# A change to a kernel

A Trainium2 kernel in raw Bass. Each change is traced through the code before it is run; then its result is given, and at the end why.

## The inputs

From the reference program:

~~~python
D_MODEL = 1024
BATCH = 1
SEQ = 256
DEPTH = 1
HEAD_DIM = 64
FOX_HEADS = 8
SWA_HEADS = 8
SWA_KV_HEADS = 2
SWA_GROUP = SWA_HEADS // SWA_KV_HEADS
WINDOW = 128
Q_BLOCK = 128
ROPE_THETA = 10000.0
N_GROUPS = 8
EXPERTS_PER_GROUP = 8
N_EXPERTS = N_GROUPS * EXPERTS_PER_GROUP
TOP_K = 2
D_EXPERT = D_MODEL // 2
MOE_BLOCK = 128
EPS = 1e-6
FOX_W = FOX_HEADS * HEAD_DIM
SWA_W = SWA_HEADS * HEAD_DIM
SWA_KV_W = SWA_KV_HEADS * HEAD_DIM
IN_SPLITS = (FOX_W, FOX_W, FOX_W, FOX_HEADS, SWA_W, SWA_KV_W, SWA_KV_W, D_MODEL, D_MODEL)
N_IN = sum(IN_SPLITS)
SPLIT_POINTS = tuple(int(v) for v in np.cumsum(IN_SPLITS)[:-1])
DEPTH_2 = 2
N_MIXERS = 2
N_MIX_HEADS = 12
W_MIX = N_MIX_HEADS * HEAD_DIM
N_MEM_HEADS = 4
W_MEM = N_MEM_HEADS * HEAD_DIM
N_MEM = 256
GMLP_CHUNK = 128
MOBA_BLOCK = 256
MOBA_TOPK = 3
MOBA_Q_BLOCK = 64
D_FF = int(math.ceil(8 * D_MODEL / 3 / 256) * 256)
ALPHA = (2.0 * DEPTH_2) ** 0.25
BETA = (8.0 * DEPTH_2) ** -0.25
LN_EPS = 1e-5
def setup_inputs(seed=0):
    out = dict(first_inputs(seed))
    for name, value in second_inputs(seed + 1).items():
        if name != "x":
            out[name + "_2"] = value
    return out
def setup_inputs(seed=0):
    import zlib
    import numpy as np
    out = dict(_drawn_inputs(seed))
    spreads = {}
    factors = {'b_gate': 4.441,
     'attn_sinks': 3.377,
     'b_group': 3.717,
     'b_expert': 4.104,
     'a_ln_v_g_2': 94.012,
     'a_ln_v_b_2': 94.418,
     'a_b_s_2': 9.187,
     'mem_2': 2.851,
     'w_mem_kv_2': 2.765}
    for name, (base, spread) in spreads.items():
        noise = np.random.default_rng([zlib.crc32(name.encode()), seed]).standard_normal(out[name].shape)
        drawn = base * np.exp(spread * noise) if base else spread * noise
        out[name] = __import__('jax').numpy.asarray(drawn.astype(out[name].dtype))
    for name, factor in factors.items():
        out[name] = (out[name] * factor).astype(out[name].dtype)
    return out
~~~

## The kernel

This version passes the check below. Parts that the changes do not touch are left out, as marked.

~~~python
import math
import numpy as np
import concourse.bass as bass
from concourse import mybir
F32 = mybir.dt.float32
F32R = mybir.dt.float32r
I32 = mybir.dt.int32
U32 = mybir.dt.uint32
ALU = mybir.AluOpType
ACT = mybir.ActivationFunctionType
X = mybir.AxisListType.X
P = 128
D = 1024
S = 256
# ... lines 15 to 23 left out
SLOT = 4096
# ... lines 25 to 41 left out
    def up(self, *points, by=1):
        self.n += by
        for point in points:
            self.at[point] = self.n
        return self.sem, by
    def of(self, point):
        return self.sem, self.at[point] if Signal.counted else self.at.get(point, 0)
# ... lines 49 to 52 left out
    def then_inc(self, *a):
        return self
# ... lines 55 to 61 left out
    def wait_ge(self, sem, value):
        if value > self.seen.get(sem.name, 0):
            self.seen[sem.name] = value
            if self.eng is not None:
                self.eng.wait_ge(sem, value)
# ... lines 67 to 100 left out
class Memory:
    def __init__(self, nc):
        self.nc = nc
        self.banks = [nc.alloc_psum_tensor(f"bank{i}", [P, 512], F32) for i in range(8)]
# ... lines 105 to 130 left out
        self.t, self.was = t, was
class Psum:
# ... lines 133 to 136 left out
    def take(self, key, signal, point, hold=False):
        i = self.free.pop(0)
        was = self.emptied[i]
        self.emptied[i] = (signal, point)
        if not hold:
            self.free.append(i)
        self.where[key] = i
        return Bank(self.tensors[i], was[0].of(was[1]) if was else (signal.sem, 0))
    def let(self, key):
        self.free.append(self.where[key])
# ... lines 147 to 150 left out
    def of(self, key):
        return self.tensors[self.where[key]]
# ... lines 153 to 164 left out
class Weights:
    def __init__(self, m, chunks, begin, loaded, s_hi, s_lo, s_used, split=0):
# ... lines 167 to 173 left out
    def load(self, sp, i):
        if i >= NR and i - NR >= self.split:
            sp.wait_ge(*self.s_lo.of(i - NR))
        view, src, _ = self.chunks[i]
        sp.dma_start(view(self.raw_[self.slot(i)]), src).then_inc(*self.loaded[self.slot(i)].up(i, by=16))
# ... lines 179 to 200 left out
class Stream:
    def __init__(self, m, chunks, loaded, s_hi, s_lo, s_used):
        self.raw, self.lo, self.hi = m.raw_b, m.lo_b, m.hi_b
# ... lines 204 to 206 left out
    def load(self, sp, i):
        if i >= NRAW:
            sp.wait_ge(*self.s_used.of(i - NRAW))
        view, src, _ = self.chunks[i]
        sp.dma_start(view(self.raw[i % NRAW]), src).then_inc(*self.loaded[i % NRAW].up(i, by=16))
# ... lines 212 to 236 left out
class Job:
    def __init__(self, m, name, heads, qt, nkt, rows_of, score, value, mask, ready, put, sinks=None):
        self.name, self.heads, self.qt, self.nkt, self.width = name, heads, qt, nkt, P * nkt
        self.score, self.value, self.mask, self.ready, self.put, self.sinks = score, value, mask, ready, put, sinks
# ... lines 241 to 245 left out
class Put:
    def __init__(self, first, dst, after=()):
        self.first, self.dst, self.after = first, dst, after
    def at(self, h0, nh, qt):
        return (slice(None), slice(self.first + h0 // 2, self.first + (h0 + nh) // 2), slice(qt * P, (qt + 1) * P))
def pair(t):
    return [w.rearrange("p (c s) -> p c s", s=S) for w in t]
def rows64(i):
    return slice(64 * i, 64 * i + 64)
def by_parity(n):
    return [list(range(0, n, 2)), list(range(1, n, 2))]
def memory_map(nc):
# ... lines 258 to 264 left out
    m.kvmem, m.wsT = sb("kvmem", 4 * 512), sb("wsT", 12 * P)
# ... lines 266 to 272 left out
    m.lo = [region(f"lo{i}", CHUNK, None, F32R) for i in range(NB)]
# ... lines 274 to 277 left out
    m.big = [region(f"big{i}", SLOT, at) for i, at in enumerate(big_at)]
# ... lines 279 to 305 left out
    m.rot, m.ck = m.wsT[:, 0:2 * 640], m.kvmem[:, :]
# ... lines 307 to 323 left out
    m.raw_b = [region(f"raw_b{i}", half, at) for i, at in enumerate(m.raw_b_at)]
    m.lo_b = [region(f"lo_b{i}", half, at, F32R) for i, at in enumerate(m.raw_b_at)]
    hi_at = [free_m + 2 * D, free_m, m.free + half, 0, half]
    m.hi_b = [region(f"hi_b{i}", half, at, F32R) for i, at in enumerate(hi_at)]
    m.xT = [region(f"xT{i}", half, EARLY if i == 0 else None, F32R) for i in range(2)]
    m.catT = [region(f"cat{i}", half, 4 * SLOT if i == 0 else None, F32R) for i in range(2)]
# ... lines 330 to 335 left out
    m.uT = region("uT", 6 * S, side)
    m.gb = [region(f"gb{i}", D) for i in range(2)]
    m.lvg, m.lvb = region("lvg", WM, side + 6 * S), region("lvb", WM, side + 6 * S + D)
    mix = side + 6 * S + 2 * D
    m.vg, m.vh = region("vg", 2 * WM, mix), region("vh", 2 * WM)
# ... lines 341 to 344 left out
    m.fT = [[region(f"f{i}{j}", 2 * S, mix if i + j == 0 else None, F32R) for j in range(2)] for i in range(3)]
    m.qb = region("qb", 6 * S, side)
    m.kb, m.vb = region("kb", 6 * S, mix), region("vb", 2 * WM)
# ... lines 348 to 363 left out
class Attention:
    def __init__(self, s, tag, buf, jobs, base, n_out, hold=0):
        self.jobs, self.base, self.hold = jobs, base, hold
# ... lines 367 to 372 left out
        self.end, self.n_out = base + len(self.units), n_out + len(self.out_at)
# ... lines 374 to 384 left out
    def turn_step(self, u):
        first = max(u + 3 + 2, self.hold)
        return min(first, len(self.units) + 4)
def pe_attend(pe, ps, a, ident, fill):
    for step in [*a.steps(), len(a.units) + 4]:
        if step % 2 == 0 and step < len(a.units):
            two = a.units[step:step + 2]
            bs = [ps.take(("score", a.base + step + i), *((a.s_exps if job.mask is None else a.s_masked), a.base + step + i))
                  for i, (job, _) in enumerate(two)]
            job = two[0][0]
            for j, _ in two:
                for signal, point in j.ready():
                    pe.wait_ge(*signal.of(point))
            w = job.width
            for i in range(len(two[0][1])):
                parts = [job.score(hs[i], job.qt, w) for _, hs in two]
                for k in range(len(parts[0])):
                    for b, part in zip(bs, parts):
                        pe.wait_ge(*b.was)
                        last = pe.matmul(b.t[:, i * w:(i + 1) * w], part[k][0], part[k][1],
                                         start=(k == 0), stop=(k == len(part) - 1))
            last.then_inc(*a.s_score.up(a.base + step))
        for go in fill.get(step, ()):
            go()
        if 0 <= step - 2 < len(a.units):
# ... lines 410 to 412 left out
            b = ps.take(("p", a.base + u), a.s_p_out, a.base + u)
            pe.wait_ge(*b.was)
# ... lines 415 to 418 left out
        for job, k in a.ripe(step):
            h0, nh = job.groups[k]
            n = a.out_at[job.name, k]
            b = ps.take(("o turned", n), a.s_o_lo, n)
            pe.wait_ge(*b.was)
# ... lines 424 to 427 left out
        if 0 <= step - 3 < len(a.units):
# ... lines 429 to 431 left out
            for i, h in enumerate(hs):
                k = h // PER_BANK
                n = a.out_at[job.name, k]
                if ("o", n) not in job.opened:
                    job.opened[("o", n)] = ps.take(("o", n), a.s_o_out, n, hold=True)
                    pe.wait_ge(*job.opened[("o", n)].was)
# ... lines 438 to 443 left out
            if a.last(u):
                for k in range(len(job.groups)):
                    ps.let(("o", a.out_at[job.name, k]))
def act_attend(act, ps, a, fill):
    for step in [*a.steps(), len(a.units) + 4]:
        if step % 2 == 0 and step < len(a.units):
            for u in range(step, min(step + 2, len(a.units))):
                job, hs = a.units[u]
                nh, w = len(hs), job.width
                p3 = a.p[u % 4][:, 0:nh * w].rearrange("p (h k) -> p h k", h=nh)
                src = p3
                if job.mask is None:
                    src = ps.of(("score", a.base + u))[:, 0:nh * w].rearrange("p (h k) -> p h k", h=nh)
                act.wait_ge(*a.s_peak.of(a.base + u))
                if u >= 4:
                    act.wait_ge(*a.s_p_turned.of(a.base + u - 4))
                for i, h in enumerate(hs):
                    last = act.activation(p3[:, i, :], src[:, i, :], ACT.Exp, bias=job.nm[:, h:h + 1],
                                          scale=SCALE if job.mask is None else 1.0, accum_out=job.sm[:, h:h + 1])
                if a.last(u) and job.sinks is not None:
                    act.wait_ge(*a.s_sink.of(a.base + u))
                    last = act.activation(job.rc, job.rc, ACT.Exp)
                last.then_inc(*a.s_exps.up(a.base + u))
        for go in fill.get(step, ()):
            go()
        for job, k in a.ripe(step):
            h0, nh = job.groups[k]
            n = a.out_at[job.name, k]
            h3, _ = pair(job.put.dst)
            act.wait_ge(*a.s_o_turned.of(n))
            act.copy(h3[job.put.at(h0, nh, job.qt)], ps.of(("o turned", n))[:, 0:nh * 64].rearrange(
                "p (c s) -> p c s", s=P)).then_inc(*a.s_o_hi.up(n))
def dve_attend(dve, ps, a, fill):
    for step in [*a.steps(), len(a.units) + 4]:
        if step % 2 == 0 and step < len(a.units):
            for u in range(step, min(step + 2, len(a.units))):
# ... lines 480 to 483 left out
                pick = slice(hs[0], hs[-1] + 1, hs[1] - hs[0])
# ... lines 485 to 507 left out
        for go in fill.get(step, ()):
# ... lines 509 to 527 left out
        if 0 <= step - 3 < len(a.units) and a.last(step - 3):
# ... lines 529 to 538 left out
            for k, (h0, nh) in enumerate(job.groups):
# ... lines 540 to 546 left out
class Program:
    def __init__(self, nc, T, m, s):
# ... lines 549 to 554 left out
        self.sp = Lane(nc.sync if live else None)
        self.lanes = (self.pe, self.act, self.dve, self.pool, self.sp)
        self.ps = Psum(m.banks)
# ... lines 558 to 560 left out
    def first_plan(self):
# ... lines 562 to 567 left out
        self.w_a = Weights(m, chunks, -len(chunks) % NR, s.ring_a, s["hi"], s["lo"], s["used"])
# ... lines 569 to 587 left out
        self.mix = Attention(s, "", (m.pb_a, m.ptb_a, m.osb_a), jobs, 0, 0, hold=7)
        self.mix.s_sink = s["sink"]
        self.attended = self.mix.end - 1
    def sp_first(self):
        sp, m, s, T = self.sp, self.m, self.s, self.T
# ... lines 593 to 607 left out
        for dst, src in ((m.wr3[:, :, 0:8], T["w_group"][0].rearrange("(p c) n -> p c n", c=KT)),
# ... lines 609 to 612 left out
            sp.dma_start(dst, src).then_inc(*s["router"].up("all", by=16))
# ... lines 614 to 616 left out
        def free(i):
            lo, hi = m.big_at[i], m.big_at[i] + SLOT
            n = len(self.w_a.chunks)
            for k in range(NR + 2 * NB):
                if k * CHUNK < hi and (k + 1) * CHUNK > lo:
                    if k < NR:
                        sp.wait_ge(*s["lo"].of(max(c for c in range(n) if self.w_a.slot(c) == k)))
# ... lines 624 to 635 left out
        sp.wait_ge(*s["o_turned"].of(self.mix.n_out - 1))
# ... lines 637 to 640 left out
    def pool_first(self):
# ... lines 642 to 648 left out
        pool.affine_select(out=m.ident[:, :], in_=m.ident[:, :], compare_op=ALU.not_equal, fill=1.0, base=0,
# ... lines 650 to 654 left out
        pool.affine_select(out=m.tri[:, 0:P], in_=m.tri[:, 0:P], compare_op=ALU.is_ge, fill=0.0, base=0,
                           pattern=[[1, P]], channel_multiplier=-1).then_inc(*filled())
        pool.wait_ge(*own.now())
        pool.affine_select(out=m.tri_x[:, :], in_=m.tri_x[:, :], compare_op=ALU.is_gt, fill=0.0, base=0,
                           pattern=[[1, P]], channel_multiplier=-1).then_inc(*filled())
        pool.wait_ge(*own.now())
        pool.affine_select(out=m.m_fox[:, P:], in_=m.m_fox[:, P:], compare_op=ALU.is_ge, fill=NEG, base=0,
                           pattern=[[-1, P]], channel_multiplier=1).then_inc(*filled())
        pool.wait_ge(*own.now())
        pool.affine_select(out=m.m_swa[:, P:], in_=m.m_swa[:, P:], compare_op=ALU.is_ge, fill=NEG, base=0,
                           pattern=[[-1, P]], channel_multiplier=1).then_inc(*filled())
        pool.wait_ge(*own.now())
        pool.affine_select(out=m.m_swa[:, 0:P], in_=m.m_swa[:, 0:P], compare_op=ALU.is_gt, fill=NEG, base=0,
# ... lines 668 to 682 left out
        for r in (0, 64):
# ... lines 684 to 686 left out
            pool.affine_select(out=m.ckv[r:r + 8], in_=m.ckv[r:r + 8], compare_op=ALU.not_equal, fill=1.0, base=0,
                               pattern=[[-1, 8], [0, S]], channel_multiplier=1).then_inc(*filled())
            pool.wait_ge(*own.now())
            pool.affine_select(out=self.d8[r + 32:r + 40, :], in_=self.d8[r + 32:r + 40, :],
                               compare_op=ALU.not_equal, fill=1.0, base=0, pattern=[[-1, 8]],
                               channel_multiplier=1).then_inc(*own.up("ck"))
    def across(self, w, src, name, evicted, ready):
        pe = self.pe
        wh, wl, i = w.get(pe)
        sh, sl = pair(src)
        b = self.ps.take(name, evicted, name)
        pe.wait_ge(*b.was)
        for c in range(KT):
            pe.wait_ge(*ready[0].of((ready[1], c // 2)))
            for j in range(2):
                n = slice(j * P, (j + 1) * P)
                last = pe.mm3(b.t[:, j * S:(j + 1) * S], wh[:, c, n], wl[:, c, n], sh[:, c, :], sl[:, c, :],
                              c + j == 0, c + j == KT)
        last.then_inc(*w.s_used.up(i, name))
    def down(self, w, src, name, evicted, ready):
        pe = self.pe
        wh, wl, i = w.get(pe)
        sh, sl = pair(src)
        b = self.ps.take(name, evicted, name)
        pe.wait_ge(*b.was)
        for c in range(KT):
            pe.wait_ge(*ready[0].of((ready[1], c // 2)))
            for t in range(2):
                at = slice(t * P, (t + 1) * P)
# ... lines 716 to 718 left out
    def onto(self, w, banks, src, name, emptied, ready, c0, begin, end, tag=None):
        pe = self.pe
        wh, wl, i = w.get(pe)
        sh, sl = pair(src)
        sides = [(t, h) for t in range(2) for h in range(2)]
        order = [(c, t, h) for t, h in sides for c in range(2)] if end else [(c, t, h) for c in range(2) for t, h in sides]
        for c, t, h in order:
            if len(banks) < 4:
                banks.append(self.ps.take((name, len(banks)), emptied, (name, len(banks)), hold=True))
                pe.wait_ge(*banks[-1].was)
            for signal, point in ready(c):
                pe.wait_ge(*signal.of(point))
            n, half = slice(t * P, (t + 1) * P), slice(h * 512, (h + 1) * 512)
            last = pe.mm3(banks[2 * t + h].t[:, :], sh[:, c0 + c, n], sl[:, c0 + c, n], wh[:, c, half], wl[:, c, half],
                          begin and c == 0, end and c == 1)
            if c == 1 and end:
                last.then_inc(*w.s_used.up(i, (name, 2 * t + h)))
                self.ps.let((name, 2 * t + h))
            elif (c, t, h) == order[-1]:
                last.then_inc(*w.s_used.up(i, (name, "chunk", tag)))
    def pe_first(self):
        pe, ps, m, s, w = self.pe, self.ps, self.m, self.s, self.w_a
        b = ps.take("an", s["vec"], "attn")
# ... lines 742 to 744 left out
        bs = [ps.take(("xn", c), s["hT"], ("w", c // 2)) for c in range(0, KT, 2)]
# ... lines 746 to 754 left out
        hT = (s["hT"], "lo")
        for n in ("q0", "q1"):
            self.across(w, m.hT, n, s["evicted"], hT)
        b = ps.take("vec", s["vec"], "all")
        pe.wait_ge(*b.was)
        pe.wait_ge(*s["vrow"].of("all"))
        pe.transpose(b.t[:, 0:88], m.vrow[0:88, :], m.ident[0:88, 0:88]).then_inc(*s["vec_turned"].up("all"))
        for n in ("k0", "k1"):
            self.across(w, m.hT, n, s["evicted"], hT)
# ... lines 764 to 767 left out
        for t in range(2):
            b = ps.take(("pf", t), s["evicted"], ("pf", t))
            pe.wait_ge(*b.was)
            for c in range(KT):
                at = slice(t * P, (t + 1) * P)
# ... lines 773 to 776 left out
        def gate(i):
            return lambda: self.across(w, m.hT, ("gate", i), s["evicted"], hT)
        gate(0)()
        b = ps.take("forget", s["forget"], "all")
        pe.wait_ge(*b.was)
# ... lines 782 to 791 left out
        def turn_rotated():
            for t in range(2):
                b = ps.take(("rot", t), s["rot_out"], t)
                pe.wait_ge(*b.was)
# ... lines 796 to 799 left out
            b = ps.take(("rot", "k"), s["rot_out"], "k")
            pe.wait_ge(*b.was)
# ... lines 802 to 805 left out
        def onward(k, i):
            wh, wl, chunk = w.get(pe, by_four)
            pe.wait_ge(*s["o_lo"].of(("swa1" if k else "fox1", 0)))
            for j in range(0, 4, 2):
                b = ps.take(("on", k, i, j), s["gated"], ("read", k, i, j))
                pe.wait_ge(*b.was)
                for h in range(2):
                    n = slice((j + h) * P, (j + h + 1) * P)
# ... lines 814 to 819 left out
        fill = {step: [gate(i)] for step, i in zip((0, 1, 2, 4, 6), range(3, 8))}
        fill.update({3: [turn_rotated], 13: [lambda: onward(0, 0)], 15: [lambda: onward(0, 1)]})
        pe_attend(pe, ps, self.mix, m.ident, fill)
        for i in range(2):
            onward(1, i)
        banks = []
        for c in (0, 2, 4, 6):
            self.onto(w, banks, m.mT, "x1", s["x_attended"], lambda k: [(s["mT"], (c + k) // 2)], c, c == 0, c == 6)
        bs = [ps.take(("h2", c), s["h2T"], c) for c in range(0, KT, 2)]
        for t in range(2):
            pe.wait_ge(*s["x_attended"].of(("x1", 2 * t + 1)))
            for c in range(0, KT, 2):
                pe.wait_ge(*bs[c // 2].was)
# ... lines 833 to 839 left out
        b = ps.take("logits", s["route"], "lt")
        pe.wait_ge(*b.was)
# ... lines 842 to 846 left out
        b = ps.take("logits_T", s["route"], "lg")
        pe.wait_ge(*b.was)
# ... lines 849 to 852 left out
        bs = [ps.take(("mem", c), s["memT"], c) for c in range(0, KT, 2)]
        for t in range(2):
            pe.wait_ge(*s["mem"].of("all"))
            for c in range(0, KT, 2):
                pe.wait_ge(*bs[c // 2].was)
# ... lines 858 to 865 left out
        b = ps.take("count", s["rounds"], "max", hold=True)
        pe.wait_ge(*b.was)
# ... lines 868 to 873 left out
        ps.let("count")
        self.pe_gather(0, *(s[n] for n in ("sel", "gathered", "xe", "gsel_turned", "gselT")))
    def pe_gather(self, q, s_sel, s_gathered, s_xe, s_gsel_turned, s_gselT):
        pe, ps, m = self.pe, self.ps, self.m
# ... lines 878 to 882 left out
        for k0 in (0, 4):
            b = ps.take(("xe", q, k0), s_xe, (q, k0))
            pe.wait_ge(*b.was)
# ... lines 886 to 890 left out
        b = ps.take(("gselT", q), s_gselT, q)
        pe.wait_ge(*b.was)
# ... lines 893 to 899 left out
    def act_first(self):
        act, ps, m, s, w = self.act, self.ps, self.m, self.s, self.w_a
# ... lines 902 to 916 left out
        def evict(name, dst, src):
            act.wait_ge(*s["used"].of(name))
            act.copy(dst, src).then_inc(*s["evicted"].up(name))
        at = [0]
        def split(n=NB):
            w.upper(act, at[0] + n)
            at[0] += 1
# ... lines 924 to 973 left out
        def sigmoids():
            act.wait_ge(*s["evicted"].now())
            for i in range(2):
                at_ = slice(i * 8 * S, (i + 1) * 8 * S)
                act.activation(m.gates[:, at_], m.gates[:, at_], ACT.Sigmoid).then_inc(*s["sigmoid"].up(i))
        fill = {step: [gate(i)] for step, i in zip((0, 1, 2, 4, 6), range(3, 8))}
        fill.update({3: [rotated], 9: [sigmoids], 13: [split], 15: [split]})
        act_attend(act, ps, self.mix, fill)
        for i in range(2):
            split()
            for j in (0, 2):
                at_ = slice((4 * i + j) * S, (4 * i + j + 2) * S)
                act.wait_ge(*s["gated"].of(("sum", i, j)))
                act.copy(m.mT[0][:, at_], m.gates[:, 8 * S:][:, at_]).then_inc(*s["mT_hi"].up((i, j), "all"))
# ... lines 988 to 1010 left out
    def dve_split(self, dst, gain, off, tmp, turned, s_hi, s_w, name, midway=None):
        dve, m = self.dve, self.m
        late = None
        def rest():
            g, l, w, h = late
            dve.wait_ge(*s_hi.of(g if name is None else (name, g)))
            dve.tensor_tensor(l, w, h.bitcast(F32), ALU.subtract).then_inc(
                *s_w.up(("lo", g) if name is None else (name, g)))
        for c in range(0, KT, 2):
            g = c // 2
            w = tmp[:, g % 2 * 2 * S:(g % 2 + 1) * 2 * S]
            src = turned(c)
            for i in range(2):
                of = 0.0 if off is None else m.vec[:, off + c + i:off + c + i + 1]
                last = dve.tensor_scalar(w[:, i * S:(i + 1) * S], src[:, i * S:(i + 1) * S],
                                         m.vec[:, gain + c + i:gain + c + i + 1], of, ALU.mult, ALU.add)
            last.then_inc(*s_w.up(("w", g) if name is None else (name, "w", g)))
            if late:
                rest()
# ... lines 1030 to 1033 left out
        rest()
    def dve_first(self):
        dve, ps, m, s, w = self.dve, self.ps, self.m, self.s, self.w_a
# ... lines 1037 to 1041 left out
        def turned(c):
# ... lines 1043 to 1045 left out
            if c >= 4:
                dve.wait_ge(*s["hT"].of(("lo", c // 2 - 2)))
# ... lines 1048 to 1050 left out
        def split(n=NB):
            w.lower(dve, at[0] + n)
            at[0] += 1
# ... lines 1054 to 1085 left out
        for cv in (c1v, c2v, 2 * math.pi - c1v - c2v):
            dve.wait_ge(*rope.now())
            dve.scalar_tensor_tensor(ang, rn, -cv, ang, ALU.mult, ALU.add).then_inc(*rope.up(("rest", cv)))
# ... lines 1089 to 1111 left out
        for t in range(2):
# ... lines 1113 to 1122 left out
            for at_, i, j, op in ((0, 0, 1, ALU.subtract), (32, 2, 3, ALU.add)):
                qo = rot3[:, t, 0:512].rearrange("p (g k d) -> p k g d", g=4, k=2)[:, :, :, at_:at_ + 32]
                ko = rot3[:, t, 512:640].rearrange("p (k d) -> p k d", k=2)[:, :, at_:at_ + 32]
# ... lines 1126 to 1131 left out
        def fox_part(i):
            split()
            dve.wait_ge(*s["sigmoid"].of(1))
            for j in (0, 2):
                at_ = slice((4 * i + j) * S, (4 * i + j + 2) * S)
                dve.wait_ge(*s["used"].of(("on", 0, i, j)))
                dve.tensor_tensor(m.gates[:, at_], m.gates[:, at_], ps.of(("on", 0, i, j))[:, :], ALU.mult).then_inc(
                    *s["gated"].up(("read", 0, i, j)))
# ... lines 1140 to 1142 left out
        fill = {step: [split] for step in (0, 1, 2, 4, 6)}
        fill.update({13: [lambda: fox_part(0)], 15: [lambda: fox_part(1)]})
        dve_attend(dve, ps, self.mix, fill)
        for i in range(2):
            split()
            for j in (0, 2):
                at_ = slice((4 * i + j) * S, (4 * i + j + 2) * S)
                gs = m.gates[:, 8 * S:][:, at_]
                dve.wait_ge(*s["used"].of(("on", 1, i, j)))
                dve.wait_ge(*s["gated"].of(("read", 0, 1, 2)))
                dve.tensor_tensor(gs, gs, ps.of(("on", 1, i, j))[:, :], ALU.mult).then_inc(
                    *s["gated"].up(("read", 1, i, j)))
                dve.wait_ge(*s["gated"].now())
                dve.tensor_tensor(gs, gs, m.gates[:, at_], ALU.add).then_inc(*s["gated"].up(("sum", i, j)))
                h, l = (z_[:, at_] for z_ in m.mT)
# ... lines 1158 to 1241 left out
    def load_m(self, sp, i):
        view, src = self.chunks_m[i]
        ring, k = self.s.ring_m, self.slot_m(i)
        if k < NS:
            sp.dma_start(view(self.m.big[k]), src).then_inc(*ring[k].up(i, by=16))
        else:
            for j in range(2):
                n = slice(j * SLOT // 2, (j + 1) * SLOT // 2)
                sp.dma_start(self.own[j], src[:, n]).then_inc(*ring[k].up(i, by=16))
# ... lines 1251 to 1262 left out
    def last_m(self, lo):
        for k in range(NS):
            if self.m.big_at[k] < lo + KT * S and self.m.big_at[k] + SLOT > lo:
                yield max(i for i in range(len(self.chunks_m)) if self.slot_m(i) == k)
    def dve_route(self, r):
        dve, ps, m, s, v = self.dve, self.ps, self.m, self.s, self.route
# ... lines 1269 to 1356 left out
        dve, ps, m, v = self.dve, self.ps, self.m, self.route
# ... lines 1358 to 1389 left out
        sp, s, m = self.sp, self.s, self.m
# ... lines 1391 to 1393 left out
    def pe_round(self):
        pe, ps, m, s = self.pe, self.ps, self.m, self.s
# ... lines 1396 to 1401 left out
        def combine(q):
# ... lines 1403 to 1406 left out
            for t in range(2):
                for h in range(2):
                    b = ps.take(("combine", q, t, h), s["m_x"], (q, t, h))
                    pe.wait_ge(*b.was)
                    pe.matmul(b.t[:, :], m.gselT[n][:, t * P:(t + 1) * P], m.ys[n][:, h * 512:(h + 1) * 512],
                              start=True, stop=True).then_inc(*s["m_combine"].up((q, t, h)))
        def memory(layer):
            w, i = self.get_m()
            w = w.rearrange("p (c n) -> p c n", c=KT)
            b = ps.take(("km", layer), s["m_kv_out"], ("k", layer))
            pe.wait_ge(*b.was)
# ... lines 1418 to 1422 left out
            b = ps.take(("vm", layer), s["m_kv_out"], ("v", layer))
            pe.wait_ge(*b.was)
# ... lines 1425 to 1429 left out
        for q in range(NQ):
            n = q % 2
            xe = m.xT_e[n].rearrange("p (k n) -> p k n", k=8)
            h1 = ps.take(("h1", q), s["m_silu"], q, hold=True)
            h3 = ps.take(("h3", q), s["m_gated"], q, hold=True)
            pe.wait_ge(*h1.was)
            pe.wait_ge(*h3.was)
# ... lines 1437 to 1447 left out
            ps.let(("h1", q))
            ps.let(("h3", q))
            if q + 1 < NQ:
                self.pe_gather(q + 1, *(s[k] for k in ("m_sel", "m_gathered", "m_xe", "m_gsel_turned", "m_gselT")))
            b = ps.take(("hT", q), s["m_hT"], q)
            pe.wait_ge(*b.was)
# ... lines 1454 to 1459 left out
            if q == 3:
                wsr, chunk = self.get_m()
                for i in range(0, 12, 3):
                    b = ps.take(("ws", i), s["m_ws"], i)
                    pe.wait_ge(*b.was)
# ... lines 1465 to 1467 left out
            two = [ps.take(("y", q, h), s["m_y" if q + 1 < NQ else "c_y"], (q, h)) for h in range(2)]
            for b in two:
                pe.wait_ge(*b.was)
            pe.wait_ge(*s["m_hT"].of(q))
            if q + 1 < NQ:
                each, chunk = self.get_four()
                for h, b in enumerate(two):
# ... lines 1475 to 1481 left out
            for r in range(4):
                w, i = self.get_m()
                for h, b in enumerate(two):
# ... lines 1485 to 1492 left out
        act, ps, m, s = self.act, self.ps, self.m, self.s
# ... lines 1494 to 1518 left out
        act, ps, m, s = self.act, self.ps, self.m, self.s
# ... lines 1520 to 1524 left out
    def dve_round(self):
        dve, ps, m, s = self.dve, self.ps, self.m, self.s
# ... lines 1527 to 1536 left out
        for q in range(NQ):
# ... lines 1538 to 1547 left out
            if q == 3:
                for i in range(0, 12, 3):
                    dve.wait_ge(*s["m_used"].of(("ws", i)))
                    dve.tensor_tensor(m.wsT[:, i * P:(i + 3) * P].rearrange("p (g t) -> p g t", g=3),
# ... lines 1552 to 1554 left out
    def between_rounds(self):
        nc, pe, act, dve, ps, m, s, v = self.nc, self.pe, self.act, self.dve, self.ps, self.m, self.s, self.route
# ... lines 1557 to 1562 left out
        for i, (t, h) in enumerate(((0, 0), (0, 1), (1, 0), (1, 1))):
            pe.matmul(ps.tensors[others[i]][:, :], m.gselT[q % 2][:, t * P:(t + 1) * P],
                      m.ys[q % 2][:, h * 512:(h + 1) * 512], start=True, stop=True).then_inc(*s["r_combine"].up((t, h)))
        for i, (t, h) in enumerate(((0, 0), (0, 1), (1, 0), (1, 1))):
# ... lines 1567 to 1580 left out
        self.ps = Psum(m.banks)
# ... lines 1582 to 1590 left out
    def last_plan(self):
        m, s, T = self.m, self.s, self.T
        w_fin, w_fout = T["w_ffn_in_2"], T["w_ffn_out_2"]
        self.n_f = DFF // S
        chunks = []
        for layer, (wi, order) in enumerate(((T["a_w_in_2"][0], (3, 4, 5, 6, 0, 1, 2)),
# ... lines 1597 to 1599 left out
            up = [[cols(w_fin[layer], S * i), cols(w_fin[layer], DFF + S * i)] for i in range(self.n_f)]
            down = [rows(w_fout[layer], 2 * i) for i in range(self.n_f)]
            chunks += up[0] + up[1]
            for i in range(2, self.n_f):
                chunks += up[i] + ([down[i - 2]] if i < self.n_f - 1 else [])
            chunks += down[-3:]
        self.w_b = Stream(m, chunks, s.ring_b, s["hi_b"], s["lo_b"], s["used_b"])
        self.begin_ffn = (11, 11 + 3 * self.n_f + 14)
        qm3 = m.qmT.rearrange("p (c s) -> p c s", s=S)
        self.vg3, self.vh3, self.vb3 = (w.rearrange("p (t n) -> p t n", t=2) for w in (m.vg, m.vh, m.vb))
        qb3, kb3 = (w.rearrange("p (c s) -> p c s", s=S) for w in (m.qb, m.kb))
        def mem_jobs(layer):
# ... lines 1612 to 1615 left out
            return [Job(m, f"mem{layer}{qt}", 4, qt, 2, by_parity(4), score,
                        lambda h, kt: vm3[:, kt, h * 64:h * 64 + 64], None, lambda: [(s["evicted_b"], ("qm", layer))],
                        Put(6, m.catT)) for qt in range(2)]
        def moba_jobs(i):
# ... lines 1620 to 1624 left out
            return [Job(m, f"moba{i}{qt}", 4, qt, qt + 1, by_parity(4), score, value,
                        m.m_fox[:, P:] if qt == 0 else m.m_fox[:, :], lambda: [(s["evicted_b"], ("k", 1, i))],
                        Put(2 * i, m.catT)) for qt in range(2)]
        buf = (m.pb_b, m.ptb_b, m.osb_b)
        self.mem0 = Attention(s, "_b", buf, mem_jobs(0), 0, 0)
        jobs = mem_jobs(1) + [j for i in range(3) for j in moba_jobs(i)]
        self.moba = Attention(s, "_b", buf, jobs, self.mem0.end, self.mem0.n_out)
    def sp_last(self):
        sp, m, s, T, w = self.sp, self.m, self.s, self.T, self.w_b
# ... lines 1634 to 1641 left out
        for dst, src in ((m.lvg, T["a_ln_v_g_2"][0]), (m.lvb, T["a_ln_v_b_2"][0])):
            sp.dma_start(dst, src.partition_broadcast(P)).then_inc(*s["lv"].up("all", by=16))
# ... lines 1644 to 1652 left out
        for i in range(NRAW, len(w.chunks)):
            w.load(sp, i)
            if i in gains:
                n, gain, bias = gains[i]
                if n == 1:
                    sp.wait_ge(*s["vh"].of(1))
# ... lines 1659 to 1662 left out
        for j, (t, h) in enumerate(((0, 0), (0, 1), (1, 0), (1, 1))):
            n = slice(h * 512, (h + 1) * 512)
# ... lines 1665 to 1668 left out
    def pe_last(self):
        pe, ps, m, s, w = self.pe, self.ps, self.m, self.s, self.w_b
        def turn(n, t):
            for h in range(2):
                b = ps.take(("z", n, t, h), s["xT"], (n, t, h))
                pe.wait_ge(*s["x_b"].of((n, t, h)))
                pe.wait_ge(*b.was)
                for i in range(4):
                    last = pe.transpose(b.t[:, i * P:(i + 1) * P],
                                        m.x3[:, t, (4 * h + i) * P:(4 * h + i + 1) * P], m.ident[:, :])
                last.then_inc(*s["z_turned"].up((n, t, h)))
        xh, xl = pair(m.xT)
        def rows_tile(b, wh, wl, n, t, midway=None):
            at = slice(t * P, (t + 1) * P)
# ... lines 1683 to 1689 left out
        def lead(n, three):
            got = []
            for k, (name, evicted) in enumerate(three):
                wh, wl, i = w.get(pe, s["lo_first"] if n + k == 0 else None)
                b = ps.take(name, evicted, name, hold=True)
                pe.wait_ge(*b.was)
                rows_tile(b.t, wh, wl, n, 0, (lambda: turn(n, 1)) if k == 2 else
                          (lambda: pe.wait_ge(*w.s_lo.of(0))) if n + k == 0 else None)
                got.append((name, b.t, wh, wl, i))
            for name, b, wh, wl, i in got:
                rows_tile(b, wh, wl, n, 1).then_inc(*s["used_b"].up(i, name))
                ps.let(name)
        def by_rows_(name, evicted, n):
            wh, wl, i = w.get(pe)
            b = ps.take(name, evicted, name)
            pe.wait_ge(*b.was)
            rows_tile(b.t, wh, wl, n, 0)
            rows_tile(b.t, wh, wl, n, 1).then_inc(*s["used_b"].up(i, name))
        def across(name, evicted, n):
            wh, wl, i = w.get(pe)
            b = ps.take(name, evicted, name)
            pe.wait_ge(*b.was)
            pe.wait_ge(*s["xT"].of((n, 1, 1)))
            for c in range(KT):
                for j in range(2):
                    k, at = slice(j * P, (j + 1) * P), slice(j * S, (j + 1) * S)
                    last = pe.mm3(b.t[:, at], wh[:, c, k], wl[:, c, k], xh[:, c, :], xl[:, c, :], c + j == 0, c + j == KT)
            last.then_inc(*s["used_b"].up(i, name))
        def onto_tile(wl_, banks, src, name, c0, t, begin, end, ready):
            wh, wl = wl_
            sh, sl = src
            order = [(c, h) for h in range(2) for c in range(2)] if end else [(c, h) for c in range(2) for h in range(2)]
            at = slice(t * P, (t + 1) * P)
            for c, h in order:
                k = 2 * t + h
                if k not in banks:
                    b = ps.take((name, k), s["z"], (name, k), hold=True)
                    pe.wait_ge(*b.was)
                    banks[k] = b.t[:, :]
                for signal, point in ready(c0 + c, t):
                    pe.wait_ge(*signal.of(point))
                half = slice(h * 512, (h + 1) * 512)
                last = pe.mm3(banks[k], sh[:, c0 + c, at], sl[:, c0 + c, at], wh[:, c, half], wl[:, c, half],
                              begin and c == 0, end and c == 1)
                if end and c == 1:
                    ps.let((name, k))
                    if h == 0:
                        last.then_inc(*s["used_b"].up((name, k)))
            return last
        def onto(banks, src, name, c0, begin, ready):
            wh, wl, i = w.get(pe)
            onto_tile((wh, wl), banks, src, name, c0, 0, begin, False, ready)
# ... lines 1742 to 1761 stand in the diff
            pe.wait_ge(*s["f"].of(("u", layer, i)))
            for j in range(2):
                for t in range(2):
                    last = pe.transpose(b.t[:, j * S + t * P:j * S + (t + 1) * P],
                                        m.sg[i][:, t * S + j * P:t * S + (j + 1) * P], m.ident[:, :])
            last.then_inc(*s["f_turned"].up((layer, i)))
        def ffn(layer):
            n, name, banks = 2 * layer + 1, ("ffn", layer), {}
            lead(n, [(("g", layer, 0), s["silu"]), (("u", layer, 0), s["f"]), (("g", layer, 1), s["silu"])])
            by_rows_(("u", layer, 1), s["f"], n)
            def part(i):
                return pair(m.fT[i % 3]), 0, lambda c, t: [(s["f_lo"], (layer, i))]
            turn_f(layer, 0)
            for i in range(2, self.n_f):
                across(("g", layer, i), s["silu"], n)
                if i == 2:
                    turn_f(layer, 1)
                across(("u", layer, i), s["f"], n)
# ... lines 1780 to 1786 stand in the diff
                b = ps.take(("c", t, h), s["c_x"], (t, h))
                pe.wait_ge(*b.was)
                pe.wait_ge(*s["c_y"].of((q, h)))
                pe.wait_ge(*s["m_gselT"].of(q))
                pe.matmul(b.t[:, :], m.gselT[q % 2][:, t * P:(t + 1) * P], m.ys[q % 2][:, h * 512:(h + 1) * 512],
                          start=True, stop=True).then_inc(*s["c_out"].up((t, h)))
        turn(0, 0)
# ... lines 1794 to 1816 stand in the diff
        banks1 = {}
        def outs(c, t):
# ... lines 1819 to 1827 stand in the diff
        at = [0]
        def split(n=NH):
            w.upper(act, at[0] + n)
            at[0] += 1
        def split_x(n, t, halves=(0, 1)):
            for h in halves:
                act.wait_ge(*s["z_turned"].of((n, t, h)))
                act.copy(pair(m.xT)[0][:, 4 * h:4 * h + 4, t * P:(t + 1) * P],
                         ps.of(("z", n, t, h))[:, :].rearrange("p (c s) -> p c s", c=4)).then_inc(
                             *s["xT_hi"].up((n, t, h)))
        def evict(name, dst, tiles=False):
            src = ps.of(name)[:, :]
            act.wait_ge(*s["used_b"].of(name))
            act.copy(dst, src.rearrange("p (t n) -> p t n", t=2) if tiles else src).then_inc(*s["evicted_b"].up(name))
        def silu(layer, i):
            act.wait_ge(*s["used_b"].of(("g", layer, i)))
# ... lines 1844 to 1853 left out
        def ffn(layer):
# ... lines 1855 to 1859 left out
            for i in range(2, self.n_f):
# ... lines 1861 to 1866 left out
                if i < self.n_f - 1:
# ... lines 1868 to 1897 left out
        root_x(0)
        squares(1)
        split_x(0, 0, (0,))
        root_x(1)
        split_x(0, 0, (1,))
        w.upper(act, 3)
        split_x(0, 1)
        def root_v(t):
            r1 = m.tiny(f"r1_v{t}")
            act.wait_ge(*s["gmlp"].of(("var", t)))
            act.activation(r1, r1, ACT.Sqrt).then_inc(*s["root"].up(("v", t)))
        for i in range(3):
            split()
# ... lines 1911 to 1928 stand in the diff
            act.copy(m.catT[0][:, at_], m.vg[:, at_]).then_inc(*s["mix_hi"].up(i))
        split()
        self.act_warm(ACT.Sqrt)
        norm(1)
        ffn(0)
        norm(2)
        def heads(name, i):
            dst = {"q": m.qb, "k": m.kb}
            split()
            evict((name, 1, i), dst[name][:, 2 * i * S:(2 * i + 2) * S])
        for i in range(3):
            split()
            evict(("v", 1, i), self.vb3[:, :, i * S:(i + 1) * S], True)
        split()
        evict(("qm", 1), m.qmT)
        fill = {4 * i + 2 * k: [lambda i=i, name=name: heads(name, i)] for i in range(3) for k, name in enumerate("qk")}
        fill[13] = [split]
        act_attend(act, ps, self.moba, fill)
# ... lines 1947 to 1951 left out
    def dve_last(self):
        dve, ps, m, s, w = self.dve, self.ps, self.m, self.s, self.w_b
        at = [0]
        def split(n=NH):
            w.lower(dve, at[0] + n)
            at[0] += 1
        def lower_x(n, t, halves=(0, 1)):
            for h in halves:
                blocks = slice(4 * h, 4 * h + 4), slice(t * P, (t + 1) * P)
# ... lines 1961 to 1966 left out
        def normed(n, t, name):
            stat = s["stat"]
            st, ag, r1, r2 = (m.tiny(f"{k}_{n}{t}", c) for k, c in (("st", 12), ("ag", 2), ("r1", 1), ("r2", 1)))
            for h in range(2):
                zs, xs = m.z3[:, t, h * 512:(h + 1) * 512], m.x3[:, t, h * 512:(h + 1) * 512]
                dve.wait_ge(*s["used_b"].of((name, 2 * t + h)))
# ... lines 1973 to 1986 left out
            for h in range(2):
                k = slice(h * 512, (h + 1) * 512)
# ... lines 1989 to 1993 left out
        def times(layer, i):
            dve.wait_ge(*s["used_b"].of(("u", layer, i)))
# ... lines 1996 to 1998 left out
        def lower_f(layer, i):
            src = ps.of(("ft", layer, i))[:, :] if i < 2 else m.sg[i % 2]
            dve.wait_ge(*s["f_hi"].of((layer, i)))
            dve.tensor_tensor(m.fT[i % 3][1], src, m.fT[i % 3][0].bitcast(F32), ALU.subtract).then_inc(
                *s["f_lo"].up((layer, i)))
        def ffn(layer):
# ... lines 2005 to 2009 left out
            for i in range(2, self.n_f):
# ... lines 2011 to 2016 left out
                if i < self.n_f - 1:
# ... lines 2018 to 2062 left out
        def normed_v(t):
            st, ag, r1, r2 = (m.tiny(f"{k}_v{t}", n) for k, n in (("st", 18), ("ag", 2), ("r1", 1), ("r2", 1)))
            for h in range(3):
                dve.wait_ge(*s["gelu"].of(("v", 0, h)))
# ... lines 2067 to 2069 left out
            dve.bn_aggr(ag, st).then_inc(*own.up(("mean", t)))
            dve.wait_ge(*own.now())
            dve.tensor_scalar(r1, ag[:, 1:2], LN_EPS, None, ALU.add).then_inc(*own.up(("var", t)))
            dve.wait_ge(*s["root"].of(("v", t)))
            dve.reciprocal(r2, r1).then_inc(*own.up(("scale", t)))
            dve.wait_ge(*own.now())
            dve.wait_ge(*s["lv"].of("all"))
            dve.scalar_tensor_tensor(self.vh3[:, t, :], self.vg3[:, t, :], ag[:, 0:1], m.lvg, ALU.subtract,
                                     ALU.mult).then_inc(*own.up(("gain", t)))
            dve.wait_ge(*own.now())
            dve.scalar_tensor_tensor(self.vh3[:, t, :], self.vh3[:, t, :], r2, m.lvb, ALU.mult, ALU.add).then_inc(
                *s["vh"].up(t))
        for _ in range(3):
            split()
# ... lines 2084 to 2090 stand in the diff
        for i in range(0, 12, 4):
            b4 = ps.of(("sp", i))[:, :].rearrange("p (c t s) -> p c t s", c=2, t=2)
            at_ = slice((i // 2) * S, (i // 2 + 2) * S)
            v = m.vg[:, at_]
            bias = m.bsb[:, i // 2 * P:(i // 2 + 2) * P].rearrange("p (c s) -> p c s", c=2)
            dve.wait_ge(*s["spatial"].of(i))
            for c in range(2):
                last = dve.tensor_tensor(v[:, c * S:(c + 1) * S].rearrange("p (t s) -> p t s", t=2), b4[:, c],
                                         bias[:, c:c + 1, :].broadcast_to([P, 2, P]), ALU.add)
            last.then_inc(*mixed.up(("read", i)))
            dve.wait_ge(*mixed.now())
            dve.wait_ge(*s["gelu"].of(("uT", i // 4)))
            dve.tensor_tensor(v, v, m.uT[:, at_], ALU.mult).then_inc(*mixed.up(("product", i)))
            dve.wait_ge(*s["mix_hi"].of(i))
            dve.tensor_tensor(m.catT[1][:, at_], v, m.catT[0][:, at_].bitcast(F32), ALU.subtract).then_inc(
                *mixed.up(("lo", i // 4)))
        split()
        norm(1, ("mix", 0))
# ... lines 2109 to 2112 left out
        fill = {2 * k: [split] for k in range(6)}
        fill[13] = [split]
        dve_attend(dve, ps, self.moba, fill)
        norm(3, ("mix", 1))
# ... lines 2117 to 2189 left out
~~~

## The check

Each version is built for the chip and then run in the instruction-level simulator with its race detector on. The run must end, and the outputs must be finite and agree with the reference within bounds. A version can fail by a data race, a semaphore race, a deadlock, NaN or inf, wrong values, a read of memory that it has not written, or a refusal by the build. The simulator fills memory that was never written with NaN and refuses most reads of bytes that still belong to an earlier tile. The race detector takes semaphore waits and drains, with what follows from them, as order. Queue order serves between TensorE's matmuls and transposes, except in the row-tile case below; on another engine it does not order a compute instruction's write after an earlier compute instruction's read, whatever the distance. It also counts as data races, when nothing orders them, two engines on one PSUM bank and 32-partition quadrant, reads included; two matmuls from different row tiles of one tiling mode into one bank and quadrant; and two Pool instructions in which different Q7 cores both read or both write the same 16 partitions, the cores being counted from each operand's start partition. A wait on an engine's compute instruction covers its earlier compute instructions. Most reads of SBUF or PSUM bytes last written under another tensor's name are refused, padding included.

## Change 1, to the kernel above

~~~diff
--- before.py
+++ after.py
@@ -1742,20 +1742,25 @@
             onto_tile((wh, wl), banks, src, name, c0, 1, begin, False, ready).then_inc(*s["used_b"].up(i))
         def tail(n, banks, name, parts):
             got = []
-            for k, (src, c0, ready) in enumerate(parts):
+            def first():
+                src, c0, ready = parts[len(got)]
                 wh, wl, i = w.get(pe)
-                end = k == len(parts) - 1
+                end = len(got) == len(parts) - 1
                 last = onto_tile((wh, wl), banks, src, name, c0, 0, False, end, ready)
                 if end:
                     last.then_inc(*s["used_b"].up((name, 1)))
                 got.append(((wh, wl), i))
-            for k, (src, c0, ready) in enumerate(parts):
-                wl_, i = got[k]
-                end = k == len(parts) - 1
-                onto_tile(wl_, banks, src, name, c0, 1, False, end, ready).then_inc(
-                    *s["used_b"].up(i, *([(name, 3)] if end else [])))
-                if k == 1 and n < 4:
-                    turn(n, 0)
+            def rest():
+                while len(got) < len(parts):
+                    first()
+                for k, (src, c0, ready) in enumerate(parts):
+                    wl_, i = got[k]
+                    end = k == len(parts) - 1
+                    onto_tile(wl_, banks, src, name, c0, 1, False, end, ready).then_inc(
+                        *s["used_b"].up(i, *([(name, 3)] if end else [])))
+                    if k == 1 and n < 4:
+                        turn(n, 0)
+            return first, rest
         def turn_f(layer, i):
             b = ps.take(("ft", layer, i), s["f_lo"], (layer, i))
             pe.wait_ge(*b.was)
@@ -1780,7 +1785,7 @@
                 if i < self.n_f - 1:
                     src, _, ready = part(i - 2)
                     onto(banks, src, name, 0, i == 2, ready)
-            tail(n + 1, banks, name, [part(i) for i in range(self.n_f - 3, self.n_f)])
+            tail(n + 1, banks, name, [part(i) for i in range(self.n_f - 3, self.n_f)])[1]()
         q = NQ - 1
         for t in range(2):
             for h in range(2):
@@ -1794,23 +1799,25 @@
         ev = s["evicted_b"]
         lead(0, [(("v", 0, i), s["gelu"]) for i in range(3)])
         across(("qm", 0), ev, 0)
-        fill = {2 * i: [lambda i=i: across(("uT", i), ev, 0)] for i in range(3)}
+        across(("uT", 0), ev, 0)
+        def spatial():
+            for i in range(0, 12, 4):
+                b = ps.take(("sp", i), s["mixed"], ("read", i))
+                pe.wait_ge(*b.was)
+                b4 = b.t[:, :].rearrange("p (c t s) -> p c t s", c=2, t=2)
+                for t in range(2):
+                    pe.wait_ge(*s["vh"].of(t))
+                    for c in range(2):
+                        for k in range(2):
+                            h = i + 2 * c + k
+                            last = pe.matmul(b4[64 * k:64 * k + 64, c, t, :], self.vh3[:, t, h * 64:h * 64 + 64],
+                                             m.wsT[:, h * P:(h + 1) * P], start=True, stop=True)
+                last.then_inc(*s["spatial"].up(i))
+        fill = {0: [lambda: across(("uT", 1), ev, 0)], 2: [lambda: across(("uT", 2), ev, 0)], 4: [spatial]}
         pe_attend(pe, ps, self.mem0, m.ident, fill)
-        for i in range(0, 12, 4):
-            b = ps.take(("sp", i), s["mixed"], ("read", i))
-            pe.wait_ge(*b.was)
-            b4 = b.t[:, :].rearrange("p (c t s) -> p c t s", c=2, t=2)
-            for t in range(2):
-                pe.wait_ge(*s["vh"].of(t))
-                for c in range(2):
-                    for k in range(2):
-                        h = i + 2 * c + k
-                        last = pe.matmul(b4[64 * k:64 * k + 64, c, t, :], self.vh3[:, t, h * 64:h * 64 + 64],
-                                         m.wsT[:, h * P:(h + 1) * P], start=True, stop=True)
-            last.then_inc(*s["spatial"].up(i))
         banks, cat = {}, pair(m.catT)
         onto(banks, cat, ("mix", 0), 6, True, lambda c, t: [(s["o_lo_b"], ("mem01", 0))])
-        tail(1, banks, ("mix", 0), [(cat, c0, lambda c, t: [(s["mixed"], ("lo", c // 2))]) for c0 in (0, 2, 4)])
+        tail(1, banks, ("mix", 0), [(cat, c0, lambda c, t: [(s["mixed"], ("lo", c // 2))]) for c0 in (0, 2, 4)])[1]()
         ffn(0)
         lead(2, [(("v", 1, i), ev) for i in range(3)])
         across(("qm", 1), ev, 2)
@@ -1819,9 +1826,10 @@
             return [(s["o_lo_b"], (f"moba{c // 2}{t}" if c < 6 else f"mem1{t}", 0))]
         fill = {4 * i + 2 * k: [lambda i=i, name=name: across((name, 1, i), ev, 2)]
                 for i in range(3) for k, name in enumerate("qk")}
-        fill[13] = [lambda: onto(banks1, cat, ("mix", 1), 6, True, outs)]
+        first, rest = tail(3, banks1, ("mix", 1), [(cat, c0, outs) for c0 in (0, 2, 4)])
+        fill.update({13: [lambda: onto(banks1, cat, ("mix", 1), 6, True, outs)], 16: [first], 19: [first]})
         pe_attend(pe, ps, self.moba, m.ident, fill)
-        tail(3, banks1, ("mix", 1), [(cat, c0, outs) for c0 in (0, 2, 4)])
+        rest()
         ffn(1)
     def act_last(self):
         act, ps, m, s, w = self.act, self.ps, self.m, self.s, self.w_b
@@ -1911,18 +1919,20 @@
             act.wait_ge(*s["used_b"].of(("v", 0, i)))
             act.activation(self.vg3[:, :, i * S:(i + 1) * S], ps.of(("v", 0, i))[:, :].rearrange("p (t n) -> p t n", t=2),
                            ACT.Gelu_apprx_tanh).then_inc(*s["gelu"].up(("v", 0, i)))
-        for t in range(2):
-            root_v(t)
+        root_v(0)
         split()
         evict(("qm", 0), m.qmT)
+        root_v(1)
         def u_part(i):
             split()
             evict(("uT", i), m.uT[:, 2 * i * S:(2 * i + 2) * S])
-        act_attend(act, ps, self.mem0, {2 * i: [lambda i=i: u_part(i)] for i in range(3)})
-        for i in range(3):
-            at_ = slice(2 * i * S, (2 * i + 2) * S)
-            act.wait_ge(*s["evicted_b"].of(("uT", i)))
-            act.activation(m.uT[:, at_], m.uT[:, at_], ACT.Gelu_apprx_tanh).then_inc(*s["gelu"].up(("uT", i)))
+        def gelu_u():
+            for i in range(3):
+                at_ = slice(2 * i * S, (2 * i + 2) * S)
+                act.wait_ge(*s["evicted_b"].of(("uT", i)))
+                act.activation(m.uT[:, at_], m.uT[:, at_], ACT.Gelu_apprx_tanh).then_inc(*s["gelu"].up(("uT", i)))
+        u_part(0)
+        act_attend(act, ps, self.mem0, {0: [lambda: u_part(1)], 2: [lambda: u_part(2)], 3: [gelu_u]})
         for i in range(0, 12, 4):
             at_ = slice((i // 2) * S, (i // 2 + 2) * S)
             act.wait_ge(*s["mixed"].of(("product", i)))
@@ -2084,7 +2094,8 @@
         for t in range(2):
             normed_v(t)
         split()
-        dve_attend(dve, ps, self.mem0, {2 * i: [split] for i in range(3)})
+        split()
+        dve_attend(dve, ps, self.mem0, {0: [split], 2: [split]})
         mixed = s["mixed"]
         dve.wait_ge(*s["bs"].of("all"))
         dve.wait_ge(*s["vh"].now())
~~~

### Trace

1. The hunks, in order.
- `tail` becomes `first`/`rest` closures over `got`; same calls to `w.get`, `onto_tile`, `turn`.
- `ffn` calls `tail(...)[1]()`.
- PE, mem0: `across(("uT",0))` moves before `pe_attend`; uT1 at step 0, uT2 at step 2; the `sp` matmuls (three `ps.take`, waits on `vh`, increments of `spatial`) move to step 4.
- PE, moba: `first` at steps 16 and 19, `rest()` afterwards; touches `w.get`, `banks1`, `o_lo_b`.
- ACT: `root_v(1)` moves behind `evict(("qm",0))`; `u_part` 0 before attention, 1 and 2 at steps 0 and 2; `gelu_u` at step 3.
- DVE: one more `split()` before `dve_attend(mem0)`, fills at 0 and 2. No DVE or ACT fill changes for moba.

2. Is `rest()` alone equal to the old `tail`? It runs `first()` until `len(got) == len(parts)`, with `end` true for the third part, then the old second loop. The instruction sequence for `ffn` and `("mix",0)` is identical.

3. Step numbering. `by_parity(4)` gives two units per job. mem0 has 2 jobs, so 4 units; moba has 2 + 6 jobs, so 16 units. The loop runs `[*a.steps(), len(a.units) + 4]`: step 8 is last for mem0, step 20 for moba. The body of `steps()` is left out; the value stage `0 <= step - 3 < len(a.units)` needs steps up to 18, so step 16 runs. `turn_step(u)` is `min(u + 5, len + 4)` with `hold=0`. Last units of moba jobs are 1, 3, ..., 15, so outputs ripen at steps 6, 8, 10, 12, 14, 16, 18, 20 for mem10, mem11, moba00, moba01, moba10, moba11, moba20, moba21. The body of `ripe` is left out. If step 19 is skipped, `rest()` makes the call.

4. mem0 chunk counts. PE takes qm, uT0, then uT1 at step 0, uT2 at step 2. ACT: `split()` before qm, in `u_part(0)`, at step 0, at step 2: four, as before. DVE: two before, then steps 0 and 2: four. Each engine moved its split one place earlier in line with the PE, so alignment holds.

5. `root_v(1)` behind `evict(("qm",0))`: a cycle? DVE `normed_v(1)` waits `root ("v",1)`; ACT first waits `used_b ("qm",0)`; PE's `across(("qm",0))` needs the lower half of the qm chunk. `split` calls `w.lower(dve, at[0] + n)` with `n=NH`, a lookahead; the three splits before `normed_v` therefore reach NH chunks ahead. In ACT, `w.upper(act, 3)` precedes, and v0, v1, v2, qm are chunks 0 to 3, which suggests chunk 3 is split early. NH and the bodies of `upper`/`lower` are left out; with any lookahead of two or more, qm is lowered before `normed_v`. `across` also waits `xT (0,1,1)`, which DVE must produce before `normed_v`, since `lead` needs it for tile 1 of v and `normed_v` waits on `gelu ("v",0,h)`.

6. `spatial` at step 4 of mem0: bank supply. `take` pops `free[0]` and re-appends unless held. Sequence from step 0: score0, score1, uT1; step 2: score2, score3, uT2, p0; step 3: p1, o(mem00, held); step 4: sp0, sp4, sp8, p2; step 5: p3, o(mem01, held); step 6: o turned 0; step 8: o turned 1. Label the queue at step 0 as A..H. score0=A, score1=B, uT1=C, score2=D, score3=E, uT2=F, p0=G, p1=H, o0=A (held; queue B..H), sp0=B, sp4=C, sp8=D, p2=E. Unit 1's value stage at step 4 lets A: queue F, G, H, B, C, D, E, A. Step 5: p3=F, o1=G held. Step 6: o turned 0 = H; G let: queue B, C, D, E, A, F, H, G. Step 8: o turned 1 = B.

7. B's `was` is `(mixed, ("read", 0))`. PE waits on it before the transposes of o turned 1. DVE raises `("read",0)` only after `dve_attend(mem0)` returns. Does `dve_attend` itself need o turned 1? The take is `ps.take(("o turned", n), a.s_o_lo, n)`, so the bank is emptied by `s_o_lo`; ACT writes only the hi half (`s_o_hi`), and every lo half in the printed code is a DVE subtract. `dve_attend` loops over the same steps, including `len(a.units) + 4` = 8; lines 509 to 527, left out, sit where ACT has its `ripe` block. If DVE lowers o turned 1 at step 8, it waits on PE's `s_o_turned`, while PE waits on `mixed ("read",0)`, which DVE issues later: a cycle.

8. Recheck of the queue assumptions. A..H assumes eight free banks at step 0: `lead` lets its three held banks, `across` and `turn` do not hold, so all eight are free; the labels are relative. `PER_BANK` is left out; 4 heads × 64 columns = 256 fit one bank, and `outs` waits only on group 0, so one o bank per job. Lines 410 to 443 show one take for p and one per group for o.

9. Recheck of the ripe steps. For mem0, last units 1 and 3: `turn_step(1)` = 6, `turn_step(3)` = min(8, 8) = 8. Order inside step 6: no p (step − 2 = 4 is out of range), ripe takes first, then the value stage lets G. Queue before step 5: F, G, H, B, C, D, E, A. p3 pops F, appends: G, H, B, C, D, E, A, F. o1 pops G, held: H, B, C, D, E, A, F. o turned 0 pops H. The head is then B. Step 7 takes nothing. Step 8 pops B = sp0. If `o` for unit 0 and `p` differ in order by one, the head lands on another sp bank (C or D) or the count shifts; one bank fewer taken between sp0 and o turned 1 would avoid it, and the printed takes are p2, p3, o1, o turned 0: with seven other banks ahead, count them: after sp0 goes to the tail, six free banks precede it (A held): C, D, E, F, G, H are taken by sp4, sp8, p2, p3, o1, o turned 0. The seventh take is B. The count confirms step 6 whatever step the last turn runs in.

10. Can DVE escape the cycle? PE after attention waits `o_lo_b ("mem01",0)` in `onto`. The printed DVE code after `dve_attend` holds no lowering of `catT` block 6; it goes to the `sp` reads. So `s_o_lo` for mem01 rises inside `dve_attend`, from data that needs PE's transposes into B. ACT likewise blocks at `s_o_turned.of(n)`. DVE never reaches `mixed.up(("read", 0))`.

11. Earlier faults? sp0 in B waits on score1's emptying, sp4 on `evicted ("uT",1)`, sp8 on score2: all met by step 2 work. `vh` is raised before `dve_attend`. `gelu_u` waits on its own evictions; the `uT` region differs from `vh`. No race precedes.

12. moba fills, briefly. `first` at step 16 needs moba00 lowered (step 10), at 19 moba10 (step 14); four banks held from step 13 as before, no new takes. Chunk supply rests on NH, left out. This code lies beyond the stall.

13. Forecast. The certain fault is the cycle of steps 7 to 10: PE's `pe.wait_ge(*b.was)` for o turned 1 waits on `mixed ("read",0)`, issued by DVE after an attention pass that needs that transpose. It holds on every schedule and should stop the run as a deadlock.

Verdict before the run: it deadlocks (chance of passing: 6 in 100).

### Result

The version deadlocked.

~~~text
DeadlockException: Deadlock detected!
simulate(): machine quiescent with 12 timeline(s) still parked — deadlock:
  Core 0: PE waits for DVE, DVE waits for ACT, ACT waits for PE.
  The program has branches, so an instruction said to be still to come may never run.
  Core 0: PE is stuck at I-6406 (EventSemaphore, just before kernel.py:426): s_mixed (Sem230) is 0 and must be >= 1. DVE I-11075 (TensorTensor, kernel.py:2109) would add 1, but comes 3 instructions after I-11070, where DVE is stuck; 8 more instructions would add to it.
  Core 0: DVE is stuck at I-11070 (TensorTensor, kernel.py:526): s_o_hi_b (Sem149) is 1 and must be >= 2. ACT I-10485 (TensorCopy, kernel.py:474) would add 1, but ACT is stuck at it; 8 more instructions would add to it.
  Core 0: ACT is stuck at I-10485 (TensorCopy, kernel.py:474): s_o_turned_b (Sem148) is 1 and must be >= 2. PE I-6408 (Matmult
~~~

## Trying a fix

Steps 7 and 10 found it: PE awaits `s_mixed` >= 1, DVE `s_o_hi_b` >= 2, ACT `s_o_turned_b` >= 2. The seventh take after sp0 reaches its bank. `4: [spatial]` is at fault; at step 5, p2 precedes sp0 and only five takes separate sp0 from o turned 1.

~~~diff
--- before.py
+++ after.py
@@ -1814,5 +1814,5 @@
                                              m.wsT[:, h * P:(h + 1) * P], start=True, stop=True)
                 last.then_inc(*s["spatial"].up(i))
-        fill = {0: [lambda: across(("uT", 1), ev, 0)], 2: [lambda: across(("uT", 2), ev, 0)], 4: [spatial]}
+        fill = {0: [lambda: across(("uT", 1), ev, 0)], 2: [lambda: across(("uT", 2), ev, 0)], 5: [spatial]}
         pe_attend(pe, ps, self.mem0, m.ident, fill)
         banks, cat = {}, pair(m.catT)
~~~

The sp groups take C, D, E; p3, o1 and o turned 0 take F, G, H, so o turned 1 takes B, last used by p2. Bank C returns only in `onto`, after DVE can leave attention. The spatial matmuls still run inside attention. Step 5 must occur in the left-out `steps()`, as p3 and unit 2's values require. The moba fills at 16 and 19 have not run; their chunk lookahead is the chief remaining risk. Chance of passing: 85 in 100.

The patched version passed the check.

The run confirms that the cycle is gone, and that `steps()` yields step 5, which the try inferred because its body is left out: without that step `spatial` would never be issued. The moba change passes as well, though the run does not show whether `steps()` yields step 19, since `rest()` would make that call of `first`. The patched version was not run on a chip. The patch cures the fault. It gives up one step: the spatial matmuls now follow the p and value work of step 4. A fill at step 6 should also serve, with three takes between sp0 and o turned 1.

## Why change 1 failed

`Psum.take` pops `free[0]` and re-appends it unless `hold` is set, and the next taker waits on the signal recorded in `emptied`. This rule comes from the code. In the kernel before the change, the sp takes came after `pe_attend`, so no mem0 take could inherit their wait.

A chip would hang too (not run): the Trainium skill, "PSUM — Partial Sum Buffer", states that the ScalarE and VectorE queues are strict FIFO and that matmuls start in program order, so these waits cannot be met.

The trace in hindsight. Steps 6 and 7 decided it; step 9's count confirmed the bank.

Step 7, "it waits on PE's `s_o_turned`", is false: DVE is stuck on `s_o_hi_b` from ACT, and it is ACT that waits on `s_o_turned_b`. Step 9, "seven other banks ahead", is false: six are ahead, as the same step then counts. Step 9's claim that another order of `o` for unit 0 and `p` moves the head to C or D, or shifts the count, is false too: swapping the two takes of step 3 changes only which bank is held, six banks still precede B, and o turned 1 still gets B.

Steps 3, 5, 7, 8, 10 and 12 rested on left-out lines (`steps`, `ripe`, `NH`, `PER_BANK`, DVE's lowering). The message confirms that DVE stalls inside mem0's attention. The patched version keeps the `root_v(1)` move and the moba fills, which settles the doubts of steps 5 and 12 for the simulator. The trace named no second fault.

To carry over. When a matmul block that takes banks from a rotating PSUM queue moves into the middle of another stage, count the takes until each bank comes round again. Then check that the instruction that empties the bank is not queued behind work that needs the new taker.
